# A change to a kernel

A Trainium2 kernel in Tile. Each change is traced through the code before it is run; then its result is given, and at the end why.

## The inputs

From the reference program:

~~~python
D_MODEL = 1024
BATCH = 1
SEQ = 512
DEPTH = 1
D_MIX = D_MODEL
DIFF_WIDTH = D_MIX // 2
DIFF_HEADS = 4
DIFF_QK_DIM = 64
DIFF_V_DIM = DIFF_WIDTH // DIFF_HEADS
NSA_WIDTH = D_MIX - DIFF_WIDTH
NSA_HEADS = 8
NSA_HEAD_DIM = NSA_WIDTH // NSA_HEADS
NSA_KV_HEADS = 2
NSA_GROUP = NSA_HEADS // NSA_KV_HEADS
CMP_BLOCK = 32
CMP_STRIDE = 16
CMP_HIDDEN = 256
SEL_BLOCK = 64
SEL_TOPK = 8
N_LOCAL_BLOCKS = 2
FORCE_BONUS = 1000.0
WINDOW = 512
Q_BLOCK = 128
SEL_Q_BLOCK = 32
RMS_EPS = 1e-6
NEG_BIG = -1e30
COL_DIFF_Q = DIFF_HEADS * 2 * DIFF_QK_DIM
COL_DIFF_K = DIFF_HEADS * 2 * DIFF_QK_DIM
COL_DIFF_V = DIFF_WIDTH
COL_DIFF_Z = DIFF_WIDTH
COL_NSA_Q = NSA_WIDTH
COL_NSA_KV = 6 * NSA_KV_HEADS * NSA_HEAD_DIM
COL_NSA_Z = NSA_WIDTH
COL_NSA_GATE = 3 * NSA_HEADS
IN_COLS = COL_DIFF_Q + COL_DIFF_K + COL_DIFF_V + COL_DIFF_Z + COL_NSA_Q + COL_NSA_KV + COL_NSA_Z + COL_NSA_GATE
D_CONV = 512
CONV_K = 3
N_HEADS = 8
HEAD_DIM = 64
D_ATTN = N_HEADS * HEAD_DIM
N_IDX_HEADS = 8
def setup_inputs(seed=0):
    out = dict(first_inputs(seed))
    for name, value in second_inputs(seed + 1).items():
        if name != "x":
            out[name + "_2"] = value
    return out
def setup_inputs(seed=0):
    import zlib
    import numpy as np
    out = dict(_drawn_inputs(seed))
    spreads = {}
    factors = {'norm_g': 2.673,
     'diff_q_norm_g': 4.71,
     'diff_k_norm_g': 5.756,
     'diff_lambda_q1': 34.09,
     'diff_lambda_k2': 3.112,
     'diff_subln_g': 4.824,
     'nsa_q_norm_g': 8.0,
     'nsa_k_norm_g': 8.0,
     'cmp_pos': 3.667,
     'cmp_b1': 8.0,
     'g_mix_2': 2.696,
     'b_gate_2': 8.0,
     'g_ffn_2': 11.792,
     'g_final_2': 7.745,
     'rel_bias_2': 3.434}
    for name, (base, spread) in spreads.items():
        noise = np.random.default_rng([zlib.crc32(name.encode()), seed]).standard_normal(out[name].shape)
        drawn = base * np.exp(spread * noise) if base else spread * noise
        out[name] = __import__('jax').numpy.asarray(drawn.astype(out[name].dtype))
    for name, factor in factors.items():
        out[name] = (out[name] * factor).astype(out[name].dtype)
    return out
~~~

## The kernel

This version passes the check below. Parts that the changes do not touch are left out, as marked.

~~~python
import contextlib
import heapq
import math
import concourse.bass as bass
import concourse.tile as tile
from concourse import mybir
from concourse.masks import make_identity
F32 = mybir.dt.float32
F32R = mybir.dt.float32r
AF = mybir.ActivationFunctionType
OP = mybir.AluOpType
AX = mybir.AxisListType.X
P = 128
T = 512
NT = 4
D = 1024
EPS = 1e-6
NEG = -1e30
TAKEN = -3e38
D_FF = 2816
LAG1, LAG2, DEPTH, AHEAD = 12000, 4000, 8, 2
LAG = {"hid": 6000, "qr": 7500, "kr": 4000, "q": 6000, "k": 11000, "nk": 9500, "i": 6500, "h": 8000, "pc": 7500, "od": 4000, "or": 3000}
FILL = {"b": 900, "c0": 1200, "c1": 2800, "d0": 2000, "d1": 2000, "d2": 500, "d3": 100, "i": 1100, "n0": 1000, "n1": 600, "n2": 1000, "n3": 5100, "t": 1900}
WAHEAD, LOADS, DNS = 3, 6, 4000.0
RAWS = 2
SEQ = "d0 d1 n0 n1 n2 d2 d3 n3"
DRAIN = True
CMPAT = 1
ORDER = "dk0 dQ0 kvc dv0 nQ0:01 nkv0:01 dz nkv1 nz nQ1 dQ1 dk1 dv1"
POOL = {"s": 3, "d": 0, "n": 1, "i": 2, "t": 3, "b": 1, "f": 1}
WARM = 24
XP = 2
SPLITS = 3000
BOTH = 0
TAIL = {"d": 1, "n": 0, "b": 2, "c": 0}
BUFS = {"k8": 13, "k4": 16, "k2": 19, "kh": 4, "sm": 28}
def span(i):
    return (i + 1) * P
class Kernel:
    def __init__(self, tc, pool, psum, dram, h):
        self.tc = tc
        self.nc = tc.nc
        self.pool = pool
        self.psum = psum
        self.dram = dram
        self.h = h
        self.clock = 0.0
        self.pending = []
        self.tails = []
        self.serial = 0
        self.queue = []
        self.after = None
        self.busy = False
        self.done = set()
        self.units = []
        self.raws = {}
        self.parts = {}
        self.loaded = 0
        self.split = 0
        self.taken = 0
        self.phase = "s"
        self.credit = 0.0
        self.filling = False
    def t(self, cls, shape, dt=F32, name="w"):
        return self.pool.tile(shape, dt, name=name, tag=cls, bufs=BUFS[cls])
    def const(self, shape, name, dt=F32):
        return self.pool.tile(shape, dt, name=name, tag="c_" + name, bufs=1)
    def ps(self, shape, dt=F32, name="ps"):
        return self.psum.tile(shape, dt, name=name, tag="ps", bufs=8)
    def spend(self, ns):
        self.clock += ns
        if self.busy:
            return
        self.busy = True
        while self.pending and self.pending[0][0] <= self.clock:
            fn = heapq.heappop(self.pending)[3]
            fn()
        self.busy = False
    def advance(self):
        self.spend(max(0.0, self.pending[0][0] - self.clock))
    def defer(self, ns, fn, tag=None):
        heapq.heappush(self.pending, (self.clock + ns, self.serial, tag, fn))
        self.serial += 1
    def flush(self, tag=None):
        was, self.busy = self.busy, True
        while True:
            due = [e for e in self.pending if tag is None or e[2] == tag]
            if not due:
                break
            e = min(due, key=lambda e: e[:2])
            self.pending.remove(e)
            heapq.heapify(self.pending)
            e[3]()
        self.busy = was
    def drain(self, tag=None):
        while any(tag is None or e[2] == tag for e in self.pending):
            if not self.step():
                self.advance()
    def dense(self, tag, gen):
        self.queue.append((tag, gen, self.after))
    def step(self):
        while self.queue:
            tag, gen, after = self.queue[0]
            if after is not None and after not in self.done:
                return False
            try:
                next(gen)
                return True
            except StopIteration:
                self.queue.pop(0)
                self.done.add(tag)
        return False
    def later(self, fn, keep):
        self.tails.append(fn)
        while len(self.tails) > keep:
            self.tails.pop(0)()
        return fn
    def settle(self, fn=None):
        while self.tails if fn is None else fn in self.tails:
            self.tails.pop(0)()
    def fill(self, ns):
        self.credit = min(self.credit + ns, ns + 1300)
        while self.credit > 0 and self.queue:
            self.filling = True
            went = self.step()
            self.filling = False
            if not went:
                break
    def ensure(self, *tags):
        for tag in tags:
            while tag not in self.done:
                assert self.step() or tag in self.done, tag
            self.drain(tag) if DRAIN else self.flush(tag)
    def mm(self, out, lhsT, rhs, start, stop):
        self.nc.tensor.matmul(out, lhsT, rhs, start=start, stop=stop, skip_group_check=True)
        n = 1
        for s in rhs.shape[1:]:
            n *= s
        four = rhs.dtype == F32
        self.cost = getattr(self, "cost", 0.0) + (max(n * 1.68, 214.0) if four else max(n, 256) * 0.42)
    def mm3(self, out, a, b, start, stop):
        (ah, al), (bh, bl) = a, b
        self.mm(out, ah, bh, start, False)
        self.mm(out, ah, bl, False, False)
        self.mm(out, al, bh, False, stop)
    def tr(self, out, in_, ident):
        self.nc.tensor.transpose(out, in_, ident)
        self.cost = getattr(self, "cost", 0.0) + (56.0 if in_.dtype == F32R else 109.0)
    def tick(self):
        c, self.cost = getattr(self, "cost", 0.0), 0.0
        if self.filling and not self.busy:
            self.credit -= c
        self.spend(c)
    def unit(self, srcs, nk, n, cls="k4", ns=5160.0):
        self.units.append((srcs, nk, n, cls, ns))
    def _load(self):
        srcs, nk, n, cls, _ = self.units[self.loaded]
        raw = self.t(cls, [P, nk, n], F32, "raw")
        for c0, ap in srcs:
            self.nc.sync.dma_start(raw[:, :, c0:c0 + ap.shape[-1]], ap)
        self.raws[self.loaded] = raw
        self.loaded += 1
    def _split(self):
        _, nk, n, cls, _ = self.units[self.split]
        raw = self.raws.pop(self.split)
        hi = self.t(cls, [P, nk, n], F32R, "whi")
        lo = self.t(cls, [P, nk, n], F32R, "wlo")
        self.nc.scalar.copy(hi, raw)
        every = POOL[self.phase]
        (self.nc.gpsimd if every and self.split % every == 0 else self.nc.vector).tensor_tensor(
            lo, raw, hi.bitcast(F32), op=OP.subtract)
        self.parts[self.split] = (hi, lo)
        self.split += 1
    def prefetch(self, ahead):
        while self.loaded < min(max(self.taken, self.split) + ahead, len(self.units)):
            self._load()
    def take(self):
        j = self.taken
        self.taken += 1
        self.prefetch(RAWS)
        while self.split < len(self.units) and (
                self.split <= j or sum(u[4] for u in self.units[j + 1:self.split]) < SPLITS):
            if self.split >= self.loaded:
                if self.split > j:
                    break
                self._load()
            self._split()
            self.prefetch(RAWS)
        return self.parts.pop(j)
def krows(w, k0, nk, c0, n):
    return w[k0 * P:(k0 + nk) * P, c0:c0 + n].rearrange("(k p) n -> p k n", p=P)
def parts_of(total, step):
    out, k = [], 0
    while k < total:
        out.append((k, min(step, total - k)))
        k += step
    return out
def buckets():
    import numpy as np
    n = np.arange(512)
    large = 16 + (np.log(np.maximum(n, 1).astype(np.float32) / np.float32(16))
                  / np.float32(math.log(128 / 16)) * np.float32(16)).astype(np.int32)
    return np.where(n < 16, n, np.minimum(large, 31))
def build(tc, pool, psum, dram, h):
    nc = tc.nc
    K = Kernel(tc, pool, psum, dram, h)
    t, ps, defer, tick = K.t, K.ps, K.defer, K.tick
    V, A, G = nc.vector, nc.scalar, nc.gpsimd
    x = h["x"][0]
    w_in, w_out = h["w_in"][0], h["w_out"][0]
    w_in2, w_out2 = h["w_in_2"][0], h["w_out_2"][0]
    wa, wb = h["w_branch_a_2"][0], h["w_branch_b_2"][0]
# ... lines 213 to 216 left out
        def __missing__(self, name):
            self[name] = MAKE[name]()
            return self[name]
    S, MAKE = Lazy(), {}
    def copy(eng, o, i):
        if eng is A:
            A.copy(o, i)
        else:
            eng.tensor_copy(o, i)
    def sm(n=8, name="s"):
        return t("sm", [P, n], F32, name)
    def f32(ap):
        return ap.bitcast(F32)
    def bcast(ap, n):
        return bass.AP(tensor=ap.tensor, offset=ap.offset, ap=[[0, P]] + list(ap.ap))
    def gen_ii(tag, lhs, w, cols, n, parts, evac, packed=True, wr=None, beside=(), cls="k4", ns=5160.0):
        for k0, nk in parts:
            srcs, c = [], 0
# ... lines 235 to 241 left out
        def gen():
            banks = None
            for pi, (k0, nk) in enumerate(parts):
                wh, wl = K.take()
                if banks is None:
                    banks = [ps([P, per, n], name="acc") for _ in range(NT // per)]
                last = pi == len(parts) - 1
                for tt in range(NT):
                    a, bank = tt % per, banks[tt // per]
                    for k in range(nk):
                        K.mm3(bank[:, a, :], lhs(k0 + k, tt), (wh[:, k, :], wl[:, k, :]),
                              pi == 0 and k == 0 and a == 0, last and k == nk - 1)
                    if last and a == per - 1:
                        evac(tt - a, per, bank)
                    tick()
# ... lines 257 to 261 left out
    def gen_i(tag, rhs, w, tiles, evac, nk=8, base=0):
# ... lines 263 to 267 left out
        def gen():
            for grp in groups:
                wh, wl = K.take()
                for gi, m in enumerate(grp):
                    o = ps([P, T], name="acc")
                    for k in range(nk):
                        a = (wh[:, k, gi * P:(gi + 1) * P], wl[:, k, gi * P:(gi + 1) * P])
                        K.mm3(o, a, rhs(k), k == 0, k == nk - 1)
                        if k % 2 and k < nk - 1:
                            tick()
                            yield
# ... lines 279 to 281 left out
        K.dense(tag, gen())
    def gen_tt(tag, lhs, w, nk, evac, per=1, cls="k4"):
        blocks = parts_of(nk, per)
        for k0, n in blocks:
            K.unit([(0, krows(w[0], w[1] + k0, n, 0, D))], n, D, cls)
        def gen():
            held = [K.take() for _ in blocks]
            for tt in range(NT):
                banks = [ps([P, T], name="acc") for _ in range(2)]
                for c in range(2):
# ... lines 292 to 302 left out
    def rms_rows(halves, gB, both=False):
        ss, r = sm(2), sm(1)
        xn = [t("k2", [P, T], F32, "xn") for _ in range(2)]
        for c, a in enumerate(halves):
            junk = t("k2", [P, T], F32, "junk")
            A.activation(junk, a, AF.Square, scale=1.0 / 32.0, accum_out=ss[:, c:c + 1])
        if both:
            (G if both == 2 else V).tensor_tensor(xn[1], halves[1], gB[:, T:], op=OP.mult)
        G.tensor_scalar(r, ss[:, 0:1], ss[:, 1:2], EPS, op0=OP.add, op1=OP.add)
        G.tensor_tensor(r, r, mhalf, op=OP.pow)
        V.scalar_tensor_tensor(xn[0], halves[0], r, gB[:, :T], op0=OP.mult, op1=OP.mult)
        if both:
            A.activation(xn[1], xn[1], AF.Copy, scale=r)
        else:
            V.scalar_tensor_tensor(xn[1], halves[1], r, gB[:, T:], op0=OP.mult, op1=OP.mult)
        return xn
    def new_hT():
        return [[t("k8", [P, 4, T], F32R, "hT") for _ in range(2)] for _ in range(2)]
    def put_hT(xn, tt, hT):
        for b in range(2):
            pt = ps([P, 4, P], name="pt")
            for k in range(4):
                K.tr(pt[:, k, :], xn[b][:, k * P:(k + 1) * P], identF)
            s = slice(tt * P, (tt + 1) * P)
            A.copy(hT[0][b][:, :, s], pt)
            V.tensor_sub(hT[1][b][:, :, s], pt, f32(hT[0][b][:, :, s]))
        tick()
    def lhs_of(name):
        def f(k, tt):
            a = S[name]
            if K.pending:
                K.flush((name, tt))
            s = slice(tt * P, (tt + 1) * P)
            return a[0][k // 4][:, k % 4, s], a[1][k // 4][:, k % 4, s]
        return f
    def rhs_of(name):
        def f(k):
            a = S[name]
            for tt in range(NT if K.pending else 0):
                K.flush((name, tt))
            return a[0][k // 4][:, k % 4, :], a[1][k // 4][:, k % 4, :]
        return f
    xin = [t("k4", [P, D], F32, "xt") for _ in range(NT)]
    gB1 = t("k4", [P, D], F32, "gB")
    def x_load(tt):
        for c in range(XP):
            a = slice(c * D // XP, (c + 1) * D // XP)
            nc.sync.dma_start(xin[tt][:, a], x[tt * P:(tt + 1) * P, a])
    x_load(0)
    nc.sync.dma_start(gB1, bcast(h["norm_g"][0], D))
    x_load(1)
    mhalf = K.const([P, 1], "mhalf")
    V.memset(mhalf, -0.5)
    identF = K.const([P, P], "identF")
    make_identity(nc, identF)
    warm = ps([P, P], name="warm")
    for _ in range(WARM):
        K.tr(warm, identF, identF)
    identR = K.const([P, P], "identR", F32R)
    V.tensor_copy(identR, identF)
    ones = K.const([P, 1], "ones")
    V.memset(ones, 1.0)
    S["hT"] = new_hT()
    NV = 65
    maskc = K.const([P, T], "maskc")
    DM = K.const([P, T], "DM")
    cmask = K.const([P, 4, 32], "cmask")
    rowok = K.const([P, 1], "rowok")
    qsc = K.const([P, 4, 2, 4], "qsc")
    cw2 = K.const([P, 2, 2, 64], "cw2")
    rbT = K.const([8, 32], "rbT")
    rel_rows = dram.tile([8, 640], F32, name="rel_rows")
    rel_all = dram.tile([8, P, 640], F32, name="rel_all")
    vec = K.const([P, NV], "vec")
    GD = K.const([P, 64], "GD")
    GN = K.const([P, 3, 64], "GN")
    c01 = K.const([P, 2], "c01")
    def constants():
        vrow = t("k2", [P, P], F32, "vrow")
        G.memset(vrow, 0.0)
        nc.sync.dma_start(vrow[0:16, :], h["b_gate_2"][0].rearrange("(r c) -> r c", c=P))
        nc.sync.dma_start(vrow[16:28, :], h["conv_w_2"][0].rearrange("k (r c) -> (k r) c", c=P))
        nc.sync.dma_start(vrow[28:29, :], h["diff_subln_g"])
        nc.sync.dma_start(vrow[29:33, :], h["cmp_b1"][0].rearrange("k (r c) -> (k r) c", c=P))
        nc.sync.dma_start(vrow[33:65, :], h["cmp_pos"][0].rearrange("k (r l) c -> (k r) (l c)", l=2))
        gv = t("k2", [P, 6, 64], F32, "gv")
        nc.sync.dma_start(gv[:, 0, :], bcast(h["diff_q_norm_g"][0], 64))
        nc.sync.dma_start(gv[:, 1, :], bcast(h["diff_k_norm_g"][0], 64))
        nc.sync.dma_start(gv[:, 2, :], bcast(h["nsa_q_norm_g"][0], 64))
        nc.sync.dma_start(gv[:, 3:6, :], bcast(h["nsa_k_norm_g"][0], 64))
        lmb = t("k2", [P, 4, 64], F32, "lmb")
        for c, nm in enumerate(("q1", "k1", "q2", "k2")):
            nc.sync.dma_start(lmb[:, c, :], bcast(h["diff_lambda_" + nm][0], 64))
        nc.sync.dma_start(cw2, h["cmp_w2"][0].rearrange("v (k p) d -> p v k d", p=P))
        dist = t("k2", [P, T], F32, "dist")
        G.iota(dist, pattern=[[1, T]], base=-384, channel_multiplier=-1, allow_small_or_imprecise_dtypes=True)
# ... lines 399 to 413 left out
        lj = t("k2", [P, 2, 64], F32, "junk")
        ls = sm(2)
        for c in range(2):
            V.tensor_tensor_reduce(out=lj[:, c, :], in0=lmb[:, 2 * c, :], in1=lmb[:, 2 * c + 1, :], scale=1.0,
                                   scalar=0.0, op0=OP.mult, op1=OP.add, accum_out=ls[:, c:c + 1])
        le = sm(2)
        A.activation(le, ls, AF.Exp)
        V.memset(c01[:, 0:1], 1.0)
        V.scalar_tensor_tensor(c01[:, 1:2], le[:, 1:2], -(0.8 - 0.6), le[:, 0:1], op0=OP.add, op1=OP.subtract)
    def relative_rows():
        nc.sync.dma_start(rbT, h["rel_bias_2"].rearrange("b h -> h b"))
        rel = t("k4", [P, 640], F32, "rel")[0:8]
        G.memset(rel, 0.0)
        bk = buckets()
        a = 0
        while a < 512:
            b = a
            while b < 512 and bk[b] == bk[a]:
                b += 1
            G.tensor_copy(rel[:, 512 - b:512 - a], rbT[:, int(bk[a]):int(bk[a]) + 1].to_broadcast([8, b - a]))
# ... lines 434 to 437 left out
    def head_rms(view, n):
        sq = t("k2", [P, n, 64], F32, "sq")
        A.activation(sq, view, AF.Square, scale=0.125)
        ss = sm(8)
        V.tensor_reduce(ss[:, :n], sq, axis=AX, op=OP.add)
        V.tensor_scalar(ss[:, :n], ss[:, :n], EPS, None, op0=OP.add)
        r = sm(8)
        G.tensor_tensor(r[:, :n], ss[:, :n], mhalf.to_broadcast([P, n]), op=OP.pow)
        return r
    def cls(n):
        return "k4" if n > 4 else "k2"
    def pair_split(src, n):
        q = t(cls(n), [P, n, 2, 64], F32R, "qs")
        A.copy(q[:, :, 0, :], src)
        V.tensor_sub(q[:, :, 1, :], src, f32(q[:, :, 0, :]))
        return q
    def dup_split(kn, n):
        kh = t(cls(n), [P, n, 2, 64], F32R, "kh")
        kl = t(cls(n), [P, n, 2, 64], F32R, "kl")
        b = kn[:, :, None, :].to_broadcast([P, n, 2, 64])
        A.copy(kh, b)
        V.tensor_sub(kl, b, f32(kh))
        return kh, kl
    def heads_T(src, n, t0, put, wait, tag):
        def go():
            for a in range(n):
                for eng, dst, srcs in put(a):
                    pt = ps([P, len(srcs), P], F32R, name="pt")
                    for c, s in enumerate(srcs):
                        K.tr(pt[:, c, :], s.rearrange("p l d -> p (l d)"), identR)
                    copy(eng, dst[:, :, (t0 + a) * P:(t0 + a + 1) * P], f32(pt))
            tick()
        defer(wait, go, tag)
# ... lines 471 to 478 left out
            def go():
                V.tensor_mul(r[:, :m], r[:, :m], qsc[:, qrow, 0:n].rearrange("p a c -> p (a c)"))
                qn = t("k2", [P, m, 64], F32, "qn")
                V.tensor_tensor(qn, view, r[:, :m, None].to_broadcast([P, m, 64]), op=OP.mult)
                qs = pair_split(qn, m)
                heads_T(qs, n, t0, lambda a: [(A, S[dst], [qs[:, 4 * a + c] for c in range(4)])], LAG["q"], dst)
            defer(LAG["qr"], go, dst)
        return evac
    def dk_evac(u):
        def evac(t0, n, bank):
            view = bank.rearrange("p a (c d) -> p (a c) d", d=64)
            r = head_rms(view, 8)
            R = t("k2", [P, 8, 64], F32, "R")
            G.tensor_tensor(R, GD[:, None, :].to_broadcast([P, 8, 64]), r[:, :, None].to_broadcast([P, 8, 64]),
                            op=OP.mult)
            def go():
                kn = t("k2", [P, 8, 64], F32, "kn")
                V.tensor_tensor(kn, view, R, op=OP.mult)
                kh, kl = dup_split(kn, 8)
                heads_T(None, n, t0, lambda a: [(A, S["dKd%d" % u], [kh[:, 4 * a + c] for c in range(4)]),
                                                (V, S["dKl%d" % u], [kl[:, 4 * a + c] for c in range(4)])],
                        LAG["k"], "dk%d" % u)
            defer(LAG["kr"], go, "dk%d" % u)
        return evac
    def dv_evac(u):
        def evac(t0, n, bank):
            d = S["dV%d" % u]
            A.copy(d[:, 0, t0:t0 + 2, :], bank)
            V.tensor_sub(d[:, 1, t0:t0 + 2, :], bank, f32(d[:, 0, t0:t0 + 2, :]))
        return evac
    def ng_evac(tt, bank):
        ex = sm(24)
        A.activation(ex, bank[:, 0, 256:280], AF.Exp, scale=-1.0)
        V.tensor_scalar(ex, ex, 1.0, None, op0=OP.add)
        V.reciprocal(gates[:, tt, :], ex)
    def softmax_rows(sc, bias, scale, n, z):
        p = t("k2", [P, T], F32, "p")
        nm = sm(1)
        V.tensor_tensor_reduce(out=p[:, :n], in0=sc[:, :n], in1=bias, scale=-scale, scalar=3e38,
                               op0=OP.add, op1=OP.min, accum_out=nm)
        S["exp"] = A.activation(p[:, :n], p[:, :n], AF.Exp, scale=-1.0, bias=nm, accum_out=z).ins
        return p
    def new_PT():
        return ([t("k4", [P, 2, T], F32R, "PTa") for _ in range(2)],
                [t("k2", [P, 2, 256], F32R, "PTb") for _ in range(2)])
    def probs_T(p, i, PT):
        pt = ps([P, i + 1, P], name="pt")
        for kt in range(i + 1):
            K.tr(pt[:, kt, :], p[:, kt * P:(kt + 1) * P], identF)
        m = min(i + 1, 2)
        pieces = [(pt[:, 0:m], [a[:, 0:m, i * P:(i + 1) * P] for a in PT[0]])]
        if i >= 2:
            pieces.append((pt[:, 2:i + 1], [a[:, 0:i - 1, (i - 2) * P:(i - 1) * P] for a in PT[1]]))
        for src, (dh, dl) in pieces:
            A.copy(dh, src)
            V.tensor_sub(dl, src, f32(dh))
        tick()
    def pv(o, PT, vals, first, last):
        for kt in range(NT):
            b = [a[:, kt, kt * P:] for a in PT[0]] if kt < 2 else [a[:, kt - 2, (kt - 2) * P:] for a in PT[1]]
            K.mm3(o[:, kt * P:], vals(kt), b, first and kt == 0, last and kt == NT - 1)
        tick()
    def pv_pair(o, PT, vals, first, last):
        for kt in range(NT):
            v = vals(kt)
            for c in range(2):
                b = PT[0][c][:, kt, kt * P:] if kt < 2 else PT[1][c][:, kt - 2, (kt - 2) * P:]
                K.mm(o[:, kt * P:], v, b, first and kt == 0 and c == 0, last and kt == NT - 1 and c == 1)
        tick()
    def fold(dst, o):
        low = t("k2", [P, T], F32, "low")
        A.copy(low[0:64], o[64:P])
        V.tensor_tensor(dst, o[0:64], low[0:64], op=OP.add)
    def scores(q, kd, kl, n):
        sc = ps([P, n], name="sc")
        K.mm(sc, q, kd[:, :n], True, False)
        K.mm(sc, q, kl[:, :n], False, True)
        return sc
    flight = [0]
    def enter():
        while flight[0] >= DEPTH:
            K.advance()
        flight[0] += 1
    def silu(name):
        if name + "s" not in S:
            z = S[name + "s"] = S[name]
            A.activation(z, z, AF.Silu)
            if name == "dz":
                for hd in range(4):
                    G.tensor_scalar(z[:, hd, :], z[:, hd, :], vec[:, 28:29], 0.8, op0=OP.mult, op1=OP.mult)
        return S[name]
    held, spread_heads = [], [0]
# ... lines 571 to 618 left out
            def tail(z=z, pp=pp, n=n):
                rz = sm(2)
                V.reciprocal(rz, z)
                V.tensor_mul(rz, rz, c01)
                G.tensor_scalar(pp[1][:, :n], pp[1][:, :n], rz[:, 1:2], 1.0, op0=OP.mult, op1=OP.mult)
                V.scalar_tensor_tensor(pp[0][:, :n], pp[0][:, :n], rz[:, 0:1], pp[1][:, :n], op0=OP.mult, op1=OP.add)
            K.later(tail, TAIL["d"])
            def go(i=i, p=pp[0], tail=tail):
                K.settle(tail)
                flight[0] -= 1
                if i == 0:
                    st["PT"] = new_PT()
                probs_T(p, i, st["PT"])
                if i == NT - 1:
                    defer(LAG2, finish, "diff")
# ... lines 634 to 640 left out
        for nm in ("dQ%d", "dKd%d", "dKl%d", "nQ%d", "nK%d"):
            MAKE[nm % u] = lambda: t("k8", [P, 4, T], F32R, "qk")
        MAKE["dV%d" % u] = lambda: t("k8", [P, 2, 4, 256], F32R, "dV")
    for nm in ("dz", "nz"):
        MAKE[nm] = lambda: t("k8", [P, 4, T], F32, "z")
    def z_evac(name, m0):
        def evac(m, o):
            A.copy(S[name][:, m - m0, :], o)
        return evac
    def nv_make():
        return t("k4", [P, 2, 4, P], F32R, "nV")
    def nkv_evac(g):
        MAKE["nV%d" % g] = nv_make
        def evac(t0, n, bank):
            kv = bank.rearrange("p a (b v d) -> p (a b) v d", v=2, d=64)
            r = head_rms(kv[:, :, 0, :], 4)
            R = t("k2", [P, 2, 2, 64], F32, "R")
# ... lines 658 to 664 left out
            def go():
                kn = t("k2", [P, 4, 64], F32, "kn")
                V.tensor_tensor(kn, kv[:, :, 0, :], R.rearrange("p a b d -> p (a b) d"), op=OP.mult)
                kh, kl = dup_split(kn, 4)
                heads_T(None, n, t0, lambda a: [(A, S["nK%d" % g], [kh[:, 2 * a], kh[:, 2 * a + 1],
                                                                   kl[:, 2 * a], kl[:, 2 * a + 1]])],
                        LAG["nk"], "nkv%d" % g)
            defer(LAG["kr"], go, "nkv%d" % g)
        return evac
    KC = K.const([P, 64], "KC")
# ... lines 675 to 697 left out
    class Compress:
        def __init__(self, v):
            self.v, self.loaded, self.k0 = v, 0, 0
        def load(self):
            if self.loaded < 16:
                K.unit([(0, krows(cw1[self.v], self.loaded, 4, 0, 256))], 4, 256, ns=860.0)
                self.loaded += 4
        def step(self):
# ... lines 706 to 718 left out
            if self.k0 == 16:
                H = t("k2", [P, 256], F32, "H")
# ... lines 721 to 737 left out
    def cmp_finish():
        for v in range(2):
# ... lines 740 to 756 left out
                def go(kd=kd):
                    pk = ps([P, 64], name="pt")
                    K.tr(pk, kd[0:64].rearrange("p a d -> p (a d)"), identF[0:64, 0:64])
                    A.copy(KC, pk)
                    tick()
                defer(2500, go, "kc")
            else:
# ... lines 764 to 770 left out
                def split():
                    VB = t("k4", [P, 8, P], F32R, "VB")
                    A.copy(VB[:, :, 0:64], VBf)
                    V.tensor_sub(VB[:, :, 64:P], VBf, f32(VB[:, :, 0:64]))
                    S["VB"] = VB
                defer(5000, split, "vb")
            tick()
    def cmp_attention(g):
        st = {}
        def rows(tt):
# ... lines 781 to 793 left out
            def tail():
                V.reciprocal(z, z)
                V.tensor_mul(z, z, gates[:, tt, 4 * g:4 * g + 4])
                if tt == 0:
                    V.tensor_scalar(z, z, rowok, None, op0=OP.mult)
                G.tensor_tensor(s, s, z[:, :, None].to_broadcast([P, 4, 32]), op=OP.mult)
            K.later(tail, TAIL["c"])
            def go():
                K.settle(tail)
                if tt == 0:
                    st["pc"] = ps([P, 4, P], name="pt")
                K.tr(st["pc"][:, tt, :], s.rearrange("p a c -> p (a c)"), identF)
                if tt == NT - 1:
                    PC = [t("k2", [P, T], F32R, "PC") for _ in range(2)]
                    pc = st["pc"].rearrange("p a b -> p (a b)")
                    A.copy(PC[0], pc)
                    V.tensor_sub(PC[1], pc, f32(PC[0]))
                    S["PC%d" % g] = PC
                tick()
# ... lines 813 to 815 left out
    def nsa_pair(j, fill, beside=None):
# ... lines 817 to 844 left out
        for item in range(4):
# ... lines 846 to 850 left out
            for i in range(NT):
# ... lines 852 to 856 left out
                def tail(z=z, p=p, n=n, i=i, hd=hd, br=br):
                    V.reciprocal(z, z)
                    G.tensor_scalar(p[:, :n], p[:, :n], z, gates[:, i, 8 * (br + 1) + hd:8 * (br + 1) + hd + 1],
                                    op0=OP.mult, op1=OP.mult)
                K.later(tail, TAIL["n"])
                def go(i=i, p=p, item=item, tail=tail):
                    K.settle(tail)
                    flight[0] -= 1
                    if i == 0:
                        st[item] = new_PT()
                    probs_T(p, i, st[item])
                    if i == NT - 1:
                        defer(LAG2, lambda item=item: finish(item), "nsa")
                defer(LAG1, go, "nsa")
                tick()
                K.fill(fill)
    MAKE["oTn"] = lambda: [t("k8", [P, 4, T], F32R, "oTn") for _ in range(2)]
    MAKE["oTd"] = lambda: [t("k8", [P, 4, T], F32R, "oTd") for _ in range(2)]
    def oTd_split(hd):
        a = S["oTd"]
        A.copy(a[0][:, hd, :], S["dz"][:, hd, :])
        V.tensor_sub(a[1][:, hd, :], S["dz"][:, hd, :], f32(a[0][:, hd, :]))
    def X_load(src):
        a = [t("k8", [P, NT, T], F32, "X") for _ in range(2)]
        for c in range(2):
            nc.sync.dma_start(a[c], src[:, c * T:(c + 1) * T].rearrange("(a p) n -> p a n", p=P))
        return a
    x1d = dram.tile([T, D], F32, name="x1d")
    MAKE["X"] = lambda: X_load(x)
    def X_store(tt, halves):
        for c in range(2):
            nc.sync.dma_start(x1d[tt * P:(tt + 1) * P, c * T:(c + 1) * T], halves[c])
        if tt == NT - 1:
            S.pop("X")
            MAKE["X"] = lambda: X_load(x1d)
    def pair_lhs(name):
        def f(k, tt):
            s = slice(tt * P, (tt + 1) * P)
            return S[name][0][:, k, s], S[name][1][:, k, s]
        return f
    def add_X(c0):
        def evac(t0, n, bank):
            xs = S["X"][c0 // T][:, t0:t0 + n, c0 % T:c0 % T + 256]
            V.tensor_tensor(xs, bank, xs, op=OP.add)
        return evac
    def add_rows(tt, banks):
        halves = []
        for c in range(2):
            xs = S["X"][c][:, tt, :]
            V.tensor_tensor(xs, banks[c], xs, op=OP.add)
            halves.append(xs)
        return halves
    def gain(name):
        g = t("k4", [P, D], F32, "gB")
        nc.sync.dma_start(g, bcast(h[name][0] if name != "g_final_2" else h[name], D))
        return g
    for nm in ("g_mix_2", "g_ffn_2", "g_final_2"):
        MAKE[nm] = lambda nm=nm: gain(nm)
    def next_norm(gname, tag, store=None):
        def evac(tt, banks):
            halves = add_rows(tt, banks)
            if store is not None:
                store(tt, halves)
            xn = rms_rows(halves, S[gname])
            defer(LAG["h"], lambda: put_hT(xn, tt, S[tag]), (tag, tt))
        return evac
# ... lines 923 to 938 left out
    }
    for nm in ORDER.split():
        nm, _, b = nm.partition(":")
        makers[nm](**({"beside": [cmp[int(v)] for v in b]} if b else {}))
# ... lines 943 to 945 left out
    K.after, nm, k0 = ends[early]
    for c0 in range(0, D, 256):
        gen_ii("%s%d" % (nm, c0), pair_lhs(nm), w_out, [(c0, 256)], 256, [(0, 4)], add_X(c0), wr=k0)
    K.after, nm, k0 = ends[final]
    gen_tt("wo", pair_lhs(nm), (w_out, k0), 4, next_norm("g_mix_2", "h2", X_store))
    MAKE["h2"] = new_hT
    h2l, h2r = lhs_of("h2"), rhs_of("h2")
    iws = K.const([P, NT, 8], "iws")
    for u in range(2):
        for nm in ("iQ%d", "bQ%d"):
            MAKE[nm % u] = lambda: t("k8", [P, 4, T], F32R, "qk")
    for nm in ("iK", "bK"):
        MAKE[nm] = lambda: t("k4", [P, 2, T], F32R, "bK")
    def bv_make():
        return t("k2", [P, 4, P], F32R, "bV")
    MAKE["bV"] = bv_make
    def i_evac(u):
        def evac(tt, n, bank):
            qs = pair_split(bank[:, 0, 0:256].rearrange("p (c d) -> p c d", d=64), 4)
            heads_T(None, 1, tt, lambda a: [(A, S["iQ%d" % u], [qs[:, c] for c in range(4)])], LAG["i"], "idx")
            if u == 0:
                kh, kl = dup_split(bank[:, :, 256:320], 1)
                heads_T(None, 1, tt, lambda a: [(V, S["iK"], [kh[:, 0], kl[:, 0]])], LAG["i"], "idx")
            else:
                A.activation(iws[:, tt, :], bank[:, 0, 256:264], AF.Copy, scale=8 ** -0.5 * 64 ** -0.5)
        return evac
    def bq_evac(u):
        def evac(tt, n, bank):
# ... lines 974 to 978 left out
            if u == 0:
                kh, kl = dup_split(bank[:, :, 256:320], 1)
                heads_T(None, 1, tt, lambda a: [(V, S["bK"], [kh[:, 0], kl[:, 0]])], LAG["i"], "bq")
            else:
                v = S["bV"]
                A.copy(v[:, tt, 0:64], bank[:, 0, 256:320])
                V.tensor_sub(v[:, tt, 64:P], bank[:, 0, 256:320], f32(v[:, tt, 0:64]))
        return evac
    MAKE["yc"] = lambda: [t("k8", [P, 4, T], F32R, "yc") for _ in range(2)]
    for c in range(4):
        MAKE["sg%d" % c] = lambda: t("k8", [P, 4, T], F32, "sg")
    def conv_evac(m, o):
        kind, c = m // 4, m % 4
# ... lines 992 to 1009 left out
    def gate_evac(m, o):
        sg = S["sg%d" % (m // 4)][:, m % 4, :]
        if m < 8:
            S["sig"] = A.activation(sg, o, AF.Sigmoid, bias=vec[:, m:m + 1]).ins
        else:
            A.copy(sg, o)
    def ya_evac(m, o):
        sg = S["sg%d" % (m // 4)][:, m % 4, :]
        V.tensor_tensor(sg, o, sg, op=OP.mult)
    MAKE["m"] = lambda: [[t("k8", [P, 4, T], F32R, "mg") for _ in range(2)] for _ in range(2)]
    def yb_evac(m, o):
        mg = t("k2", [P, T], F32, "mg1")
        V.tensor_tensor(mg, o, S["sg%d" % (2 + m // 4)][:, m % 4, :], op=OP.mult)
        G.tensor_tensor(mg, mg, S["sg%d" % (m // 4)][:, m % 4, :], op=OP.add)
        mh, ml = [a[m // 4][:, m % 4, :] for a in S["m"]]
        A.copy(mh, mg)
        V.tensor_sub(ml, mg, f32(mh))
    def rhs4(name):
        def f(k):
            return S[name][0][:, k, :], S[name][1][:, k, :]
        return f
    K.after = None
# ... lines 1032 to 1038 left out
    gen_i("gb", h2r, w_in2, list(range(8, 16)), gate_evac, base=2760)
    K.after = "dsa"
    MAKE["at"] = lambda: [t("k8", [P, 4, T], F32R, "at") for _ in range(2)]
    gen_i("yb", rhs4("at"), wb, list(range(8)), yb_evac, nk=4)
    for c0 in range(0, D, 256):
        gen_ii("wo2%d" % c0, lhs_of("m"), w_out2, [(c0, 256)], 256, [(0, 4)], add_X(c0))
    m_lhs = lhs_of("m")
    gen_tt("wo2", lambda k, tt: m_lhs(k + 4, tt), (w_out2, 4), 4, lambda tt, banks: rows_evac(tt, banks))
    K.after = None
    doubles = list(range(11))
    chunks = [(0, 2)] + [(f, 4) for f in range(2, 22, 4)]
    def final_evac(tt, banks):
        halves = add_rows(tt, banks)
        o = rms_rows(halves, S["g_final_2"], True)
        for c in range(2):
            nc.sync.dma_start(out[tt * P:(tt + 1) * P, c * T:(c + 1) * T], o[c])
    def act_make():
        return [t("k8", [P, 4, T], F32R, "act") for _ in range(2)]
    for f0, nf in chunks:
        MAKE["act%d" % f0] = act_make
        lhs = pair_lhs("act%d" % f0)
        K.after = "full%d" % f0
        if f0 + nf < 22:
            for c0 in range(0, D, 256):
                gen_ii("dn%d_%d" % (f0, c0), lhs, wd, [(c0, 256)], 256, parts_of(nf, 2), add_X(c0), wr=f0,
                       cls="k2", ns=DNS)
        else:
            gen_tt("dn", lhs, (wd, f0), nf, final_evac)
    def split_of(src, eng, name, early=False):
        if early:
            both = t("k8", [P, 2, 4, 256], F32R, name + "h")
            hi, lo = both[:, 0], both[:, 1]
        else:
            hi, lo = t("k4", [P, 4, 256], F32R, name + "h"), t("k4", [P, 4, 256], F32R, name + "l")
        A.copy(hi, src)
        eng.tensor_tensor(lo, src, f32(hi), op=OP.subtract)
        return hi, lo
    class Pair:
        def __init__(self, d):
            self.d, self.w, self.b, self.raw = d, {}, {}, None
            self.prepared = 0
        def fetch(self, nm):
            r = t("k4", [P, 4, 256], F32, "raw")
            nc.sync.dma_start(r, krows(wg if nm[1] == "1" else wu, 4 * (nm[0] == "2"), 4, self.d * 256, 256))
            return r
        def load(self):
            if self.raw is None:
                self.raw = {nm: self.fetch(nm) for nm in ("11", "21", "12", "22")}
        def begin(self):
            for n, nm in (("1", "11"), ("2", "21")):
                self.w[n] = split_of(self.fetch(nm), V, "w", self.d == 0)
            self.prepared = 2
        def prepare(self, upto):
            steps = ("1", "2", "6", "5", "7", "4", "3")
            self.load()
            R = self.raw
            while self.prepared <= upto and self.prepared < 7:
                n = steps[self.prepared]
                if n == "1":
                    src = R["11"]
                elif n == "2":
                    src = R["21"]
                elif n == "6":
                    self.t1, self.t2 = [t("k4", [P, 4, 256], F32, "sum") for _ in range(2)]
                    V.tensor_tensor(self.t1, R["12"], R["11"], op=OP.subtract)
                    V.tensor_tensor(self.t2, R["22"], self.t1, op=OP.subtract)
                    src = self.t2
                elif n == "5":
                    src = self.t1
                elif n == "7":
                    V.tensor_tensor(R["12"], R["12"], R["22"], op=OP.subtract)
                    src = R["12"]
                elif n == "4":
                    V.tensor_tensor(R["21"], R["21"], self.t2, op=OP.subtract)
                    src = R["21"]
                else:
                    src = R["22"]
                self.w[n] = split_of(src, V, "w")
                self.prepared += 1
        def product(self, n, bank, first):
            wh, wl = self.w.pop(n)
            a = S["hA" + {"1": "11", "2": "12", "3": "S4", "4": "22", "5": "S1", "6": "S2", "7": "S3"}[n]]
            for f in range(2):
                for k in range(4):
                    s = slice(f * P, (f + 1) * P)
                    K.mm3(bank[:, f, :], (wh[:, k, s], wl[:, k, s]), (a[:, 0, k, :], a[:, 1, k, :]),
                          first and f == 0 and k == 0, True)
            tick()
        def keep(self, bank):
            s = t("k2", [P, 2, 256], F32, "part")
            A.copy(s, bank)
            return s
        def add(self, bank, part):
            s = t("k2", [P, 2, 256], F32, "gu")
            V.tensor_tensor(s, bank, part, op=OP.add)
            return s
        def close(self, c, gate, up):
            f0 = next(a for a, n in chunks if a <= 2 * self.d < a + n)
            act, r = S["act%d" % f0], 2 * self.d - f0
            sg = gate if c == 0 else t("k2", [P, 2, 256], F32, "sl")
            A.activation(sg, gate, AF.Silu)
            V.tensor_tensor(sg, up, sg, op=OP.mult)
            hi, lo = [a[:, r:r + 2, c * 256:(c + 1) * 256] for a in act]
            A.copy(hi, sg)
            V.tensor_sub(lo, sg, f32(hi))
# ... lines 1144 to 1165 left out
    for nm in ("11", "12", "22", "S1", "S2", "S3", "S4"):
        MAKE["hA" + nm] = lambda: t("k8", [P, 2, 4, 256], F32R, "hA")
    rows3, sums3 = {}, {}
    pairs = [Pair(d) for d in doubles]
# ... lines 1170 to 1176 left out
        for nm, src in blocks:
# ... lines 1178 to 1184 left out
    def rows_evac(tt, banks):
        rows3[tt] = rms_rows(add_rows(tt, banks), S["g_ffn_2"])
        defer(LAG["h"] if tt < 2 else 1e9, lambda: put_hA(tt), ("h3", tt))
        if tt < 2:
            pairs[tt].begin()
        else:
            xn, x0 = rows3[tt], rows3[tt - 2]
            s = sums3[tt] = [t("k2", [P, T], F32, "xs") for _ in range(4)]
            V.tensor_tensor(s[0], xn[0], xn[1], op=OP.add)
            V.tensor_tensor(s[1], s[0], x0[0], op=OP.subtract)
            V.tensor_tensor(s[2], xn[0], x0[0], op=OP.subtract)
            V.tensor_tensor(s[3], x0[1], s[1], op=OP.subtract)
    def feed_forward():
# ... lines 1198 to 1205 left out
        for tt in range(2):
            K.flush(("h3", tt))
        went = 0
        for j, (d, n) in enumerate(plan):
# ... lines 1210 to 1216 left out
            if n not in "12":
                for tt in range(2, NT):
                    K.flush(("h3", tt))
            pairs[d].step(n)
            if n == "3":
                K.done.update("full%d" % f0 for f0, nf in chunks if f0 + nf == 2 * d + 2 and d < 10)
            while went < int(due[j] + 1e-6) and K.step():
                went += 1
        K.done.add("full18")
# ... lines 1226 to 1229 left out
    K.prefetch(3)
    for tt in range(NT):
        halves = [xin[tt][:, 0:T], xin[tt][:, T:D]]
        xn = rms_rows(halves, gB1, BOTH)
        if tt == 0:
            K._split()
# ... lines 1236 to 1240 left out
    def compressed(g):
        if g == 0:
            K.ensure(*[b.split(":")[0] for b in ORDER.split() if ":" in b])
            K.drain("hid")
            K.drain("kc")
        rows = cmp_attention(g)
        for tt in range(NT):
            rows(tt)
            K.fill(FILL["c%d" % g])
        K.done.add("rows%d" % g)
    needs = {"d0": ("dQ0", "dk0"), "d2": ("dQ1", "dk1"), "n0": ("nQ0", "nkv0"), "n2": ("nQ1", "nkv1")}
    jobs = SEQ.split()
    left = [job for job in jobs if job[0] == early]
    for job in jobs:
# ... lines 1255 to 1273 left out
    def index_scores(i, fill):
        n = span(i)
        acc = t("k2", [P, T], F32, "acc")
        for hd in range(8):
            sc = scores(S["iQ%d" % (hd // 4)][:, hd % 4, i * P:(i + 1) * P], S["iK"][:, 0], S["iK"][:, 1], n)
            r = t("k2", [P, T], F32, "r")
            A.activation(r[:, :n], sc, AF.Relu)
            V.scalar_tensor_tensor(acc[:, :n], r[:, :n], iws[:, i, hd:hd + 1],
                                   maskc[:, T - n:] if hd == 0 else acc[:, :n], op0=OP.mult, op1=OP.add)
            tick()
            K.fill(fill)
        return acc
    def top_mask(i, acc, fill):
        n = span(i)
        for _ in range(16):
            m8 = sm(8)
            V.max(m8, acc[:, :n])
            V.match_replace(acc[:, :n], m8, acc[:, :n], TAKEN)
            K.fill(fill)
        V.tensor_scalar(S["M"][:, i - 1, :n], acc[:, :n], TAKEN, NEG, op0=OP.not_equal, op1=OP.mult)
    MAKE["M"] = lambda: t("k8", [P, 3, T], F32, "M")
    dsa_steps = [(hd, i) for hd in range(8) for i in range(NT)]
    bias = {}
    def dsa_bias(k):
        if k >= len(dsa_steps):
            return
        hd, i = dsa_steps[k]
        n = span(i)
        if i == 0:
            S["tb"] = t("k2", [P, T], F32, "tb")
            nc.sync.dma_start(S["tb"], bass.AP(tensor=rel_all.tensor, offset=rel_all.offset + hd * P * 640 + 127,
                                               ap=[[639, P], [1, T]]))
        bias[k] = t("k2", [P, T], F32, "bm")
        G.tensor_tensor(bias[k][:, :n], S["tb"][:, T - n:],
                        maskc[:, T - n:] if i == 0 else S["M"][:, i - 1, :n], op=OP.add)
    def dsa_head(hd, fill):
        st = {}
        def finish():
            e = hd % 2
            o = ps([P, T], name="o")
            pv_pair(o, st["PT"], lambda kt: S["bV"][:, kt, :], True, True)
            if e == 0:
                S["ob"] = t("k2", [P, T], F32, "ob")
            fold(S["ob"][64 * e:64 * e + 64], o)
            if e:
                S["last"] = A.copy(S["at"][0][:, hd // 2, :], S["ob"]).ins
                V.tensor_sub(S["at"][1][:, hd // 2, :], S["ob"], f32(S["at"][0][:, hd // 2, :]))
# ... lines 1321 to 1329 left out
            def tail(z=z, p=p, n=n):
                V.reciprocal(z, z)
                G.tensor_scalar(p[:, :n], p[:, :n], z, 1.0, op0=OP.mult, op1=OP.mult)
            K.later(tail, TAIL["b"])
            def go(i=i, p=p, tail=tail):
                K.settle(tail)
                flight[0] -= 1
                if i == 0:
                    st["PT"] = new_PT()
                probs_T(p, i, st["PT"])
                if i == NT - 1:
                    defer(LAG2, finish)
# ... lines 1342 to 1370 left out
NAMES = [
# ... lines 1372 to 1376 left out
def emit(tc, h, stage="all"):
    with tc.tile_pool(name="sb", bufs=1) as pool, \
            tc.tile_pool(name="ps", bufs=1, space=bass.MemoryType.PSUM) as psum, \
            tc.tile_pool(name="dr", bufs=1, space=bass.MemoryType.DRAM) as dram, \
            contextlib.nullcontext():
        build(tc, pool, psum, dram, h)
def kernel(**inputs):
# ... lines 1384 to 1388 left out
    for name in NAMES:
        a = np.ascontiguousarray(inputs[name])
        arrays["in_" + name] = a
        h[name] = nc.dram_tensor("in_" + name, a.shape, mybir.dt.from_np(a.dtype), kind="ExternalInput").ap()
    h["out"] = nc.dram_tensor("out_0", (1, T, D), F32, kind="ExternalOutput").ap()
# ... lines 1394 to 1398 left out
~~~

## The check

Each version is built for the chip and then run in the instruction-level simulator with its race detector on. The run must end, and the outputs must be finite and agree with the reference within bounds. A version can fail by a data race, a semaphore race, a deadlock, NaN or inf, wrong values, a read of memory that it has not written, or a refusal by the build. The simulator fills memory that was never written with NaN and refuses most reads of bytes that still belong to an earlier tile. Tile gives a tile its slot at its first write; tiles of one tag take their slots in the order in which the code first writes them, while other ready work may be reordered; a deadlock over slots is found when the kernel is built.

## Change 1, to the kernel above

~~~diff
--- before.py
+++ after.py
@@ -23,6 +23,7 @@
 FILL = {"b": 900, "c0": 1200, "c1": 2800, "d0": 2000, "d1": 2000, "d2": 500, "d3": 100, "i": 1100, "n0": 1000, "n1": 600, "n2": 1000, "n3": 5100, "t": 1900}
 WAHEAD, LOADS, DNS = 3, 6, 4000.0
 RAWS = 2
+KF = ("11", "21")
 SEQ = "d0 d1 n0 n1 n2 d2 d3 n3"
 DRAIN = True
 CMPAT = 1
@@ -33,7 +34,7 @@
 SPLITS = 3000
 BOTH = 0
 TAIL = {"d": 1, "n": 0, "b": 2, "c": 0}
-BUFS = {"k8": 13, "k4": 16, "k2": 19, "kh": 4, "sm": 28}
+BUFS = {"k8": 13, "k4": 13, "kf": 3, "k2": 19, "kh": 4, "sm": 28}
 def span(i):
     return (i + 1) * P
 class Kernel:
@@ -167,7 +168,7 @@
         lo = self.t(cls, [P, nk, n], F32R, "wlo")
         self.nc.scalar.copy(hi, raw)
         every = POOL[self.phase]
-        (self.nc.gpsimd if every and self.split % every == 0 else self.nc.vector).tensor_tensor(
+        (self.nc.gpsimd if every and self.split and self.split % every == 0 else self.nc.vector).tensor_tensor(
             lo, raw, hi.bitcast(F32), op=OP.subtract)
         self.parts[self.split] = (hi, lo)
         self.split += 1
@@ -342,14 +343,14 @@
                 K.flush((name, tt))
             return a[0][k // 4][:, k % 4, :], a[1][k // 4][:, k % 4, :]
         return f
-    xin = [t("k4", [P, D], F32, "xt") for _ in range(NT)]
+    xin = [t("kf" if tt < 3 else "k4", [P, D], F32, "xt") for tt in range(NT)]
     gB1 = t("k4", [P, D], F32, "gB")
     def x_load(tt):
         for c in range(XP):
             a = slice(c * D // XP, (c + 1) * D // XP)
-            nc.sync.dma_start(xin[tt][:, a], x[tt * P:(tt + 1) * P, a])
+            (nc.scalar if tt == 1 else nc.sync).dma_start(xin[tt][:, a], x[tt * P:(tt + 1) * P, a])
+    nc.scalar.dma_start(gB1, bcast(h["norm_g"][0], D))
     x_load(0)
-    nc.sync.dma_start(gB1, bcast(h["norm_g"][0], D))
     x_load(1)
     mhalf = K.const([P, 1], "mhalf")
     V.memset(mhalf, -0.5)
@@ -1078,7 +1079,7 @@
             self.d, self.w, self.b, self.raw = d, {}, {}, None
             self.prepared = 0
         def fetch(self, nm):
-            r = t("k4", [P, 4, 256], F32, "raw")
+            r = t("kf" if nm in KF else "k4", [P, 4, 256], F32, "raw")
             nc.sync.dma_start(r, krows(wg if nm[1] == "1" else wu, 4 * (nm[0] == "2"), 4, self.d * 256, 256))
             return r
         def load(self):
~~~

### Trace

1. The diff, hunk by hunk.
   - `KF = ("11", "21")`: a new global, read only in `fetch`.
   - `BUFS`: tag k4 goes from 16 to 13 slots, and a new tag kf has 3.
   - `_split`: adds `and self.split`, so unit 0's low part is computed by VectorE, not GpSimd.
   - `xin`: tiles 0 to 2 take tag kf, tile 3 keeps k4.
   - `x_load`: tile 1 is loaded from the ACT queue. The gB1 load moves to the ACT queue and ahead of `x_load(0)`.
   - `fetch`: "11" and "21" go to kf, "12" and "22" stay in k4.

2. Space. xt is `[P, D]` F32, 4096 bytes per partition; raw is `[P, 4, 256]` F32, also 4096 bytes. Previously k4 took 16 × 4096 = 65536. Now 13 × 4096 + 3 × 4096 = 65536. The pool's total does not move, and `BUFS[cls]` finds "kf", so `t("kf", ...)` raises no KeyError.

3. `_split` for unit 0. `every = POOL["s"]` is 3. Before, 0 % 3 == 0 sent the subtract to GpSimd; now `self.split` is 0 and false, so VectorE gets it. Units 3 and 6 still go to GpSimd. The operands are raw (F32), `hi.bitcast(F32)` and lo, all in SBUF, and odd units already ran this same form on VectorE. All tiles start at partition 0, so the held-instruction hazard over two SBUF inputs in different quadrants does not arise. The subtraction is the same arithmetic.

4. The DMA queues. `nc.scalar.dma_start` is HWDGE, and the Trainium skill says that plain copies from SP or ACT run on the same 16 engines. It also says that nothing but the completion semaphore orders two DMAs. Does anything depend on the old SP order between x_load(0), gB1 and x_load(1)? They write three distinct tiles from the DRAM inputs `x` and `norm_g`, and the readers in `rms_rows` (`A.activation(junk, a, ...)`, `V.scalar_tensor_tensor(xn[0], halves[0], r, gB[:, :T], ...)`) take their waits from tile accesses. `bcast` repeats only the source, which is allowed. There is no cast and no transpose. Closed by those tile dependencies.

5. kf at the start. xin[0], xin[1], xin[2] are three tiles in three slots, so none waits. Their last readers are the `rms_rows` calls of tt = 0, 1, 2. The calls for x_load(2) and x_load(3) are in lines left out; since `xin[tt]` is indexed the same way, each tile keeps its writer.

6. k4 at the start: gB1, xin[3], three raws from `K.prefetch(3)`, then one hi and lo from `K._split()`. That is 7 of 13, even with `rel` beside them.

7. k4 has 3 fewer slots through the middle, where kf lies idle. Can this deadlock? A full tag is no cycle in itself: a waiting first write stalls later k4 first writes, but a cycle needs the release to depend on one of them. In the projections `take` at unit j splits j, then j+1 because the empty sum 0 < 3000, then stops at 5160. That is 4 parts plus 2 raws. If the left-out lines place two compress units between main units, the sums 0, 860, 1720 allow three ahead: 8 parts plus 2 raws, 10 tiles. The extra tenants on the printed lines are qs, kh, kl (released by transposes in `heads_T`), PTa (released by `pv` or `pv_pair`), nV and VB. The printed releases of qs, kh and kl need identR, PSUM and k8 targets; none first-writes another k4 tile. PTa's printed releases likewise need its own tiles, PSUM and V operands already made. A wait here costs time and, on the printed lines, forms no cycle.

8. The real cycle candidates are the `gen_tt` generators, since `held = [K.take() for _ in blocks]` keeps all pairs until tt = 3. For "wo": 4 blocks of `[P, 1, 1024]`, so 8 parts. The take at j = 3 also splits the next generator's unit (2 parts) and `prefetch(RAWS)` leaves 2 raws. That makes 12 if those follow-on units are k4, as the default class is. Then `next_norm` calls `S["g_mix_2"]`, whose gB is k4 number 13. iK and bK come only after this generator ends.

9. "wo2" likewise: 8 parts held and gB of `g_ffn_2` make 9. The units ahead are dn0, built with `cls="k2"`, so neither their parts nor their raws touch k4. At tt = 0 `pairs[0].begin()` uses `split_of(..., self.d == 0)` with early true, so k8. At tt = 1 `pairs[1].begin()` makes hi and lo for "1" and "2": 4 more, 13. Its two fetches are now kf ("11", "21"). With the raws in k4 this point would have needed more than 13; with the new tag it is full but satisfied, and nothing else is first-written in k4 until `feed_forward`.

10. kf in `begin`. Four fetches over three slots: pair 0's 11 and 21, pair 1's 11 and then 21. The fourth takes the slot of pair 0's 11, free after `A.copy(hi, src)` and the subtract. Those need only k8 targets. No cycle.

11. kf in `load`. Pair 0 fetches 11 and 21; both stay until step "6" (reads `R["11"]`) and step "4" (rewrites `R["21"]`). Suppose pair 1 also loads early: its 11 takes the third slot, and its 21 waits for pair 0's step "6". Does step "6" wait on pair 1's 21? It needs pair 0's R12, loaded by its own `load()`, and k4 slots for t1 and t2. k4 tenants by then: R12 and R22 of two pairs (4), pair 1's w parts (4), t1 and t2 (2): 10. The w6 parts bring 12. A later w5 may wait, but a part is released by its own `product`, which needs hA tiles in k8 and a bank, not pair 1's raw 21. Should the SP queue stand at pair 1's 21, its wait is for pair 0's VectorE work, whose loads precede it. The plan and `step` are left out; what is printed gives no backward edge.

12. The tail. "dn" has nf = 4 and `gen_tt` default k4: its first unit may be split and two raws loaded during the last products, 4 tiles, beside R12, R22, t1, t2 of the last pair and a few w parts; the w parts drain by products. Once held, 8 parts plus gB of g_final_2 are 9. Fits.

13. Stale bytes in kf: the raw DMA covers all of `[P, 4, 256]` and each xt half is written by `x_load` with XP = 2, so no unwritten byte is read. "12" and "22" are changed in place in k4, and "21" in kf; only tags differ.

14. Weighing. Values are untouched, space is equal, DMA queues are legal. The riskiest point is slot exhaustion in k4: the two `gen_tt` holds come to exactly 13, and `r = t("kf" if nm in KF else "k4", ...)` is what keeps the second one there. The residual risk is a deadlock through left-out lines in the feed-forward plan. The forecast is that the version passes.

Verdict before the run: it passes the check (chance of passing: 77 in 100).

### Result

The version passed the check.

## Why change 1 passed

A near version deadlocked:

~~~text
DeadlockException: Deadlock detected!
Tile raw_8593 (needed by I-8594, InstDMACopy from kernel.py::1083) is waiting for a slot of tag 'kf' of pool 'sb' (bufs=3); all of that tag's slots are held by raw_8585, raw_8589, raw_8591.
If the tiles on a line above must be live at the same time, raise bufs= for their tag or give some of them another tag.
  line 1395, in kernel: with tile.TileContext(nc, schedule_with_timeline_sim=True) as tc:
~~~

From that version to this one:

~~~diff
--- before.py
+++ after.py
@@ -24,5 +24,5 @@
 WAHEAD, LOADS, DNS = 3, 6, 4000.0
 RAWS = 2
-KF = ("11", "21", "12", "22")
+KF = ("11", "21")
 SEQ = "d0 d1 n0 n1 n2 d2 d3 n3"
 DRAIN = True
@@ -169,5 +169,5 @@
         self.nc.scalar.copy(hi, raw)
         every = POOL[self.phase]
-        (self.nc.gpsimd if every and self.split % every == 0 else self.nc.vector).tensor_tensor(
+        (self.nc.gpsimd if every and self.split and self.split % every == 0 else self.nc.vector).tensor_tensor(
             lo, raw, hi.bitcast(F32), op=OP.subtract)
         self.parts[self.split] = (hi, lo)
@@ -344,12 +344,12 @@
             return a[0][k // 4][:, k % 4, :], a[1][k // 4][:, k % 4, :]
         return f
-    xin = [t("k4", [P, D], F32, "xt") for _ in range(NT)]
+    xin = [t("kf" if tt < 3 else "k4", [P, D], F32, "xt") for tt in range(NT)]
     gB1 = t("k4", [P, D], F32, "gB")
     def x_load(tt):
         for c in range(XP):
             a = slice(c * D // XP, (c + 1) * D // XP)
-            nc.sync.dma_start(xin[tt][:, a], x[tt * P:(tt + 1) * P, a])
+            (nc.scalar if tt == 1 else nc.sync).dma_start(xin[tt][:, a], x[tt * P:(tt + 1) * P, a])
+    nc.scalar.dma_start(gB1, bcast(h["norm_g"][0], D))
     x_load(0)
-    nc.sync.dma_start(gB1, bcast(h["norm_g"][0], D))
     x_load(1)
     mhalf = K.const([P, 1], "mhalf")
~~~

The place most likely to break is tag `kf` in `Pair.load`, which fetches "11", "21", "12" and "22" in one go before `prepare` uses them. `KF = ("11", "21")` keeps it right. One load then takes two of the three kf slots, and "12" and "22" go to `k4`, whose 13 slots held in the run.

The near version had all four names in `KF`. Its message says `raw_8593`, needed by DMA `I-8594` at the fetch line, waits for a kf slot while `raw_8585`, `raw_8589` and `raw_8591` hold all three. Of the differing hunks, only `KF` decides which raws ask for kf; the near version's `xin` used k4.

The message does not name the keys. Likely the raws of one pair, or of it and the next, overlapped: `R["21"]`, `R["12"]` and `R["22"]` are read as late as steps "4", "7" and "3". Which step stayed blocked is not shown, because `step` and the plan are left out.

The rule is the message's own: tiles live together cannot exceed their tag's `bufs`. The near version got no program, so nothing reached a chip. The pass says nothing about the chip's timing.

The trace in hindsight. Step 11 decided it. It counted "11" and "21" on kf, gave the next pair's 11 the third slot, and found the wait for the next 21 ends at step "6", whose other operands sit in k4. Step 13 is false in one point: "22" is never changed in place, since `prepare` only reads `R["22"]` and rewrites `R["12"]` at step "7" and `R["21"]` at step "4". Step 3 errs in "odd units": with `every` at 3, units not divisible by 3 ran on VectorE, and unit 3 is odd yet went to GpSimd. The 7 of step 6 leaves `rel` out; with it the count is 8 of 13. None of these slips bears on the verdict. The counts recompute: 65536 bytes before and after in step 2, 13 tiles in step 9, 12 in step 11. Step 14 ranked k4 as riskiest, while the near version's run shows the thin margin in kf; a k4 shortage was not run. Steps 7, 8, 11 and 12 rested partly on left-out lines (unit order, the plan, `step`). The pass settles their deadlock doubts for this build.

To carry over. When tiles move to a new tag with few slots, count how many tiles of that tag one call fetches before any is released, and add those of the next call that may start early.
